# A change to a kernel

A Trainium2 kernel in Tile. Each change is traced through the code before it is run; then its result is given, and at the end why.

## The inputs

From the reference program:

~~~python
D_MODEL = 1024
BATCH = 1
SEQ = 256
DEPTH = 2
EPS = 1e-6
ROPE_THETA = 10000.0
NEG_INF = -1e30
D_FF = 2816
N_BRANCH = 3
MIX_WIDTH = 512
MLA_HEADS = 8
MLA_Q_RANK = 256
MLA_KV_RANK = 128
MLA_NOPE = 64
MLA_ROPE = 32
MLA_V = 64
MLA_QK = MLA_NOPE + MLA_ROPE
ATTN_BLOCK_Q = 128
GDN_HEADS = 4
GDN_DK = 128
GDN_DV = 128
GDN_CONV = 4
GDN_CHUNK = 64
MOBA_HEADS = 8
MOBA_DH = 64
MOBA_BLOCK = 256
MOBA_TOPK = 3
MOBA_QCHUNK = 64
IN_SPLITS = (
    MLA_Q_RANK,
    MLA_KV_RANK,
    MLA_ROPE,
    GDN_HEADS * GDN_DK,
    GDN_HEADS * GDN_DK,
    GDN_HEADS * GDN_DV,
    GDN_HEADS,
    GDN_HEADS,
    GDN_HEADS * GDN_DV,
    3 * MOBA_HEADS * MOBA_DH,
    N_BRANCH * D_MODEL,
)
D_IN = sum(IN_SPLITS)
SC_GROUPS = 8
SC_WIDTH = 512
SC_WIDTH_CONV = 3
CF_GROUPS = 8
CF_WIDTH = 512
CF_WIDTH_CONV = 31
EV_IN = 3 * SC_WIDTH + 2 * CF_WIDTH
EV_OUT_IN = SC_WIDTH + CF_WIDTH
LRU_HEADS = 8
LRU_WIDTH = 512
LRU_BLOCK = LRU_WIDTH // LRU_HEADS
LRU_CONV = 4
LRU_C = 8.0
def setup_inputs(seed=0):
    out = dict(first_inputs(seed))
    for name, value in second_inputs(seed + 1).items():
        if name != "x":
            out[name + "_2"] = value
    return out
def setup_inputs(seed=0):
    import zlib
    import numpy as np
    out = dict(_drawn_inputs(seed))
    spreads = {}
    factors = {'ffa_norm': 2.938,
     'mla_cq_norm': 8.0,
     'mla_ckv_norm': 8.0,
     'mla_q_norm': 8.0,
     'mla_k_norm': 8.0,
     'gdn_out_norm': 4.845,
     'moba_q_norm': 8.0,
     'moba_k_norm': 8.0,
     'ffb_norm': 3.761,
     'ev_cf_conv_b_2': 20.542,
     'ev_cf_ln_g_2': 21.388,
     'ev_cf_ln_b_2': 64.0,
     'od_lru_conv_b_2': 200.0,
     'od_lru_ba_2': 200.0,
     'od_lru_bx_2': 200.0,
     'od_q_norm_g_2': 143.672,
     'od_k_norm_g_2': 154.743,
     'ffn_conv_b_2': 64.0,
     'mix_norm_g_2': 2.86,
     'ffn_norm_g_2': 8.0,
     'od_lru_wa_2': 47.504,
     'od_lru_wx_2': 29.104,
     'od_lru_lam_2': 48.304,
     'od_lru_conv_w_2': 8.0}
    for name, (base, spread) in spreads.items():
        noise = np.random.default_rng([zlib.crc32(name.encode()), seed]).standard_normal(out[name].shape)
        drawn = base * np.exp(spread * noise) if base else spread * noise
        out[name] = jnp.asarray(drawn.astype(out[name].dtype))
    for name, factor in factors.items():
        out[name] = (out[name] * factor).astype(out[name].dtype)
    return out
~~~

## The kernel

This version passes the check below. Parts that the changes do not touch are left out, as marked.

~~~python
from contextlib import ExitStack
import numpy as np
import concourse.bass as bass
import concourse.tile as tile
from concourse import mybir
from concourse._compat import with_exitstack
F32 = mybir.dt.float32
F32R = mybir.dt.float32r
I32 = mybir.dt.int32
AF = mybir.ActivationFunctionType
OP = mybir.AluOpType
AX = mybir.AxisListType.X
S, D, DFF = 256, 1024, 2816
KD, KF = D // 128, DFF // 128
EPS = 1e-6
NEG = -1e30
MAGIC = float(0x5F3759DF)
DILS = ((128, 1), (512, 4), (2048, 16))
DOWN_KT = (8, 7, 7)
WMAX = 2048
WPIECE = 1024
EV = [12, 2.0, 2.0]
RATIO = [2.0, 1.25, 1.2, 1.65, 0.75, 1.75, 1.1]
def _runs(*spans):
    return [[(c, c + 256)] for a, b in spans for c in range(a, b, 256)]
def _mixed(*starts):
    return [[(c, c + 256)] for c in starts]
_FF_IN = _mixed(*(o + c * 256 for c in range(11) for o in (0, DFF)))
_OUT = _runs((0, D))
def _rows(chunks, *kts):
    cuts = [(sum(kts[:i]), k) for i, k in enumerate(kts)]
    return [(c, cut) for c in chunks for cut in cuts]
STREAMS = {
# ... lines 34 to 51 left out
W_MOBA, W_GDN, W_Z, W_GATES = 2, 8, 14, 16
def _pack(w, chunks):
    layers, n = w.shape[0], w.shape[-1]
    w = w.reshape(layers, -1, 128, n)
    parts = []
    for l in range(layers):
        for pieces, (k0, kk) in chunks:
            v = np.concatenate([w[l, k0:k0 + kk, :, a:b] for a, b in pieces], axis=2)
            parts.append(v.transpose(1, 0, 2).reshape(-1))
    return np.concatenate(parts)
def _lay_out_params(inp):
    cols = []
    def chan(a):
        a = np.asarray(a).reshape(-1, 128)
        cols.append(a.T)
    def taps(a):
        k, c = a.shape
        cols.append(a.reshape(k, c // 128, 128).transpose(2, 1, 0).reshape(128, -1))
    def row(a):
        cols.append(np.broadcast_to(np.asarray(a).reshape(1, -1), (128, np.asarray(a).size)))
    def pad(a):
        c = np.zeros((128, 1), np.float32)
        c[:a.size, 0] = a
        cols.append(c)
    at = {}
    def put(name, f, a):
        at[name] = sum(c.shape[1] for c in cols)
        f(a)
# ... lines 80 to 82 left out
    for l in range(2):
# ... lines 84 to 88 left out
        for nm in ("moba_q_norm", "moba_k_norm", "gdn_a_log", "gdn_dt_bias"):
            put(f"{nm}{l}", row, inp[nm][l])
        put(f"gdn_conv{l}", taps, inp["gdn_conv"][l])
        put(f"gdn_out_norm{l}", chan, inp["gdn_out_norm"][l])
        put(f"mix2_norm{l}", chan, inp["mix_norm_g_2"][l])
        put(f"ffn_norm{l}", chan, inp["ffn_norm_g_2"][l])
        put(f"ffn_conv_w{l}", taps, inp["ffn_conv_w_2"][l])
        put(f"ffn_conv_b{l}", chan, inp["ffn_conv_b_2"][l])
    put("sc_conv", taps, inp["ev_sc_conv_w_2"][0])
    put("cf_conv", taps, inp["ev_cf_conv_w_2"][0])
    put("cf_b", chan, inp["ev_cf_conv_b_2"])
    put("ln_g", chan, inp["ev_cf_ln_g_2"])
    put("ln_b", chan, inp["ev_cf_ln_b_2"])
    put("lru_conv", taps, inp["od_lru_conv_w_2"][0])
    put("lru_conv_b", chan, inp["od_lru_conv_b_2"])
    put("lru_ba", chan, inp["od_lru_ba_2"])
# ... lines 105 to 109 left out
def _constants():
# ... lines 111 to 113 left out
    def put(name, a):
        at[name] = sum(c.shape[1] for c in cols)
        cols.append(np.asarray(a, f).reshape(128, -1))
    put("ident", np.eye(128))
    same = (i[:, None] // 64) == (i[None, :] // 64)
    put("U", same & (i[:, None] <= i[None, :]))
# ... lines 120 to 140 left out
def _all(gen):
    while True:
        try:
            next(gen)
        except StopIteration as e:
            return e.value
def _mix(main, fill, ratio):
    due = 0.0
    while True:
        try:
            next(main)
        except StopIteration as e:
            return e.value
        due += ratio
        while due >= 1:
            due -= 1
            next(fill, None)
def _weave(*gens):
    gens = list(gens)
    while gens:
        for g in list(gens):
            try:
                next(g)
            except StopIteration:
                gens.remove(g)
                continue
            yield
class _Net:
    def __init__(self, ctx, tc, w, x, params, consts, lru, out, pat, cat, np_, nc_):
# ... lines 170 to 172 left out
        P = lambda name, bufs, **kw: ctx.enter_context(tc.tile_pool(name=name, bufs=bufs, **kw))
# ... lines 174 to 182 left out
        self.P = self.keep.tile([128, self.n_params], F32, name="P")
        self.C = self.keep.tile([128, self.cat["dil0"]], F32, name="C")
    def par(self, name, n, off=0):
        a = self.pat[name] + off
        return self.P[:, a:a + n]
    def con(self, name, n, off=0):
        a = self.cat[name] + off
        return self.C[:, a:a + n]
    def ps(self, name="pm"):
        return self.misc.tile([128, 512], F32, tag="pm", name=name)
    def pa(self, name="pa"):
        return self.acc.tile([128, 512], F32, tag="pa", name=name)
    def chunk(self, name, i):
# ... lines 196 to 204 left out
        st = self.wst.tile([128, WMAX], F32, tag="st", name="st")
# ... lines 206 to 209 left out
        for k0 in range(0, kt, step):
# ... lines 211 to 213 left out
            hi = self.whl.tile([128, WPIECE], F32R, tag="whi", name="whi")
            lo = self.whl.tile([128, WPIECE], F32R, tag="wlo", name="wlo")
# ... lines 216 to 220 left out
    def mm3(self, out, a, b, start, stop, **kw):
        mm = self.nc.tensor.matmul
        mm(out, a[0], b[0], start=start, stop=False, **kw)
        mm(out, a[0], b[1], start=False, stop=False, **kw)
        mm(out, a[1], b[0], start=False, stop=stop, **kw)
    def split(self, hi, lo, src, scale=None):
        nc = self.nc
        if scale is None:
            nc.scalar.activation(hi, src, AF.Copy)
            nc.vector.tensor_tensor(lo, src, hi.bitcast(F32), op=OP.subtract)
        else:
            nc.scalar.activation(hi, src, AF.Copy, scale=scale)
            nc.vector.scalar_tensor_tensor(lo, src, scale, hi.bitcast(F32), op0=OP.mult, op1=OP.subtract)
    def rsqrt(self, v, n, name="rs"):
        nc = self.nc
        y = self.tiny.tile([128, n], F32, tag=f"y{n}", name=name)
        nh = self.tiny.tile([128, n], F32, tag=f"nh{n}", name=name + "h")
        t = self.tiny.tile([128, n], F32, tag=f"t{n}", name=name + "t")
# ... lines 239 to 247 left out
    def softplus(self, dst, x, n):
        nc = self.nc
        T = lambda nm: self.tiny.tile([128, n], F32, tag=f"sp{nm}{n}", name=nm)
# ... lines 251 to 263 left out
    def rows(self, cols, name):
        nc = self.nc
        p = self.ps("prow")
        for t in range(2):
            nc.tensor.matmul(p[:, t * 128:(t + 1) * 128], cols[:, t:t + 1].to_broadcast([128, 128]),
                             self.ident, start=True, stop=True)
        r = self.nrm.tile([128, S], F32, tag="R", bufs=2, name=name)
        nc.vector.tensor_copy(r, p[:, :S])
        return r
    def norm_begin(self, gain):
        self.xh = self.nrm.tile([128, KD, S], F32R, tag="xh", name="xh")
        self.xl = self.nrm.tile([128, KD, S], F32R, tag="xl", name="xl")
        self.sq = self.nrm.tile([128, S], F32, tag="sqacc", bufs=2, name="sqacc")
        self.gain = gain
    def norm_block(self, m):
        nc = self.nc
        xm = self.x[:, m, :]
        self.split(self.xh[:, m, :], self.xl[:, m, :], xm, self.gain[:, m:m + 1])
        if m == 0:
            nc.scalar.activation(self.sq, xm, AF.Square)
        else:
            q = self.tiny.tile([128, S], F32, tag="sqm", bufs=2, name="sqm")
            nc.scalar.activation(q, xm, AF.Square)
            nc.vector.tensor_tensor(self.sq, self.sq, q, op=OP.add)
    def stats(self):
        nc = self.nc
        p = self.ps("pst")
        for t in range(2):
            nc.tensor.matmul(p[:, t:t + 1], self.sq[:, t * 128:(t + 1) * 128], self.ones[:, 0:1],
                             start=True, stop=True)
        v = self.tiny.tile([128, 2], F32, tag="vms", name="vms")
        nc.vector.tensor_scalar(v, p[:, 0:2], 1.0 / D, EPS, op0=OP.mult, op1=OP.add)
        y = self.rsqrt(v, 2, "rx")
        self.rc = self.nrm.tile([128, 2], F32, tag="rc", bufs=2, name="rc")
        nc.vector.tensor_copy(self.rc, y)
        self.R = self.rows(self.rc, "R")
    def xs(self, k):
        return self.xh[:, k, :], self.xl[:, k, :]
    def gather_T(self, p, xs, pieces, first, last, col=0, blocks=2):
        for k0, kk, hi, lo in pieces:
            for b in range(blocks):
                c = slice(col + b * 128, col + (b + 1) * 128)
                for k in range(kk):
                    self.mm3(p[:, b * S:(b + 1) * S], (hi[:, k, c], lo[:, k, c]), xs(k0 + k),
                             first == k0 + k and b == 0, last == k0 + k, skip_group_check=True)
                yield
    def gather_nat(self, p, xs, pieces, first, last, cols):
        for k0, kk, hi, lo in pieces:
            for t in range(2):
                for k in range(kk):
                    x = [a[:, t * 128:(t + 1) * 128] for a in xs(k0 + k)]
                    self.mm3(p[:, t * cols:(t + 1) * cols], x, (hi[:, k, :], lo[:, k, :]),
                             first == k0 + k and t == 0, last == k0 + k, skip_group_check=True)
                yield
    def proj_T(self, name, i, nm="pp"):
        p = self.pa(nm)
        yield from self.gather_T(p, self.xs, self.chunk(name, i), 0, KD - 1)
        return p
    def proj_nat(self, name, i, cols, nm="pn"):
        p = self.pa(nm)
        yield from self.gather_nat(p, self.xs, self.chunk(name, i), 0, KD - 1, cols)
        return p
    def Rb(self, n=2, R=None):
        return (self.R if R is None else R).unsqueeze(1).to_broadcast([128, n, S])
    def residual(self, gain, name, layer, kts, xs, scale=None):
        if gain is not None:
            self.norm_begin(gain)
        R = self.R
        for c in range(4):
            p = self.pa("pr")
            k0 = 0
            for j, kk in enumerate(kts):
                pieces = self.chunk(name, (layer * 4 + c) * len(kts) + j)
                _all(self.gather_T(p, lambda k: xs(k0 + k), pieces, -k0, sum(kts) - 1 - k0))
                k0 += kk
            self.update(gain, c, p, R, scale)
    def update(self, gain, c, p, R=None, scale=None):
        nc = self.nc
        dst = self.out.rearrange("(k p) s -> p k s", p=128)
        for b in range(2):
# ... lines 344 to 347 left out
            else:
                t = self.dx.tile([128, S], F32, name="dx")
# ... lines 350 to 355 left out
    def start(self, gain, weights):
        nc = self.nc
        dma = nc.sync.dma_start
        self.x = self.keep.tile([128, KD, S], F32, name="x")
        self.ident = self.con("ident", 128)
        self.ones = self.keep.tile([128, 128], F32, name="ones")
# ... lines 362 to 375 left out
    def ffn(self, gate, up, down, layer, scale, gain, conv=None):
        nc = self.nc
        v2 = lambda a: a.rearrange("p (b s) -> p b s", b=2)
        with ExitStack() as ctx:
            big = ctx.enter_context(self.tc.tile_pool(name="ffg", bufs=1))
            wk = ctx.enter_context(self.tc.tile_pool(name="ffw", bufs=2))
            self.dx = wk
            gh = big.tile([128, KF, S], F32R, name="gh")
            gl = big.tile([128, KF, S], F32R, name="gl")
            for c in range(11):
# ... lines 386 to 389 left out
                z = wk.tile([128, 2, S + 2], F32, tag="z", name="z")
# ... lines 391 to 393 left out
                else:
# ... lines 395 to 397 left out
                    zz = wk.tile([128, 2, S], F32, tag="zc", name="zc")
                    for b in range(2):
                        m = 2 * c + b
                        W = lambda k: cw[:, 3 * m + k:3 * m + k + 1]
# ... lines 402 to 405 left out
                th = wk.tile([128, 2, S], F32, tag="th", name="th")
# ... lines 407 to 410 left out
                g = wk.tile([128, 2, S], F32, tag="g", name="g")
# ... lines 412 to 414 left out
    def attend_p(self, at, qT, kT, sc, nsc):
        nc = self.nc
        L = self.ps("pL")
        nc.tensor.matmul(L[:, 0:128], qT[:, 0:128], kT[:, 0:128], start=True, stop=True)
        nc.tensor.matmul(L[:, 128:384], qT[:, 128:256], kT, start=True, stop=True)
        pr = at.tile([128, 384], F32, tag="pr", bufs=3, name="pr")
        mx = self.tiny.tile([128, 2], F32, tag="mx", name="mx")
        sm = self.tiny.tile([128, 2], F32, tag="sm", name="sm")
# ... lines 423 to 436 left out
    def attend_o(self, at, pr, vs, oT):
        nc = self.nc
        pt = self.ps("pPT")
        for j in range(3):
            nc.tensor.transpose(pt[:, j * 128:(j + 1) * 128], pr[:, j * 128:(j + 1) * 128], self.ident)
        PT = at.tile([128, 384], F32, tag="PT", bufs=2, name="PT")
        nc.scalar.activation(PT, pt[:, :384], AF.Copy)
        yield
        nc.tensor.matmul(oT, vs[0], PT[:, 0:256], start=True, stop=False, skip_group_check=True)
        nc.tensor.matmul(oT[:, 128:256], vs[1], PT[:, 256:384], start=False, stop=True, skip_group_check=True)
        yield
# ... lines 448 to 451 left out
        def first(h):
            pr[h] = self.attend_p(at, *T[h // 2][h % 2], sc[:, h, :], nsc[:, h, :])
# ... lines 454 to 472 left out
    def rope(self, at, x, heads, d, tabs, t):
        nc = self.nc
        h = d // 2
        bc = lambda a: a[:, t, :].unsqueeze(1).to_broadcast([128, heads, d])
        m1, m2 = (self.work(at, heads * d).rearrange("p (h d) -> p h d", h=heads) for _ in range(2))
        nc.gpsimd.tensor_tensor(m1, x, bc(tabs[0]), op=OP.mult)
        nc.gpsimd.tensor_tensor(m2, x, bc(tabs[1]), op=OP.mult)
        nc.vector.tensor_tensor(x[:, :, 0:h], m1[:, :, 0:h], m2[:, :, h:d], op=OP.add)
        nc.vector.tensor_tensor(x[:, :, h:d], m1[:, :, h:d], m2[:, :, 0:h], op=OP.add)
    def rope_tables(self, pool, gain, d, name):
        out = []
        for nm in ("cos", "sin"):
            t = pool.tile([128, 2, d], F32, name=f"{name}{nm}")
            self.nc.gpsimd.tensor_tensor(t, self.con(f"{nm}{d}", 2 * d).rearrange("p (t d) -> p t d", t=2),
                                         gain.unsqueeze(1).to_broadcast([128, 2, d]), op=OP.mult)
            out.append(t)
        return out
    def mixer(self, l, gain):
        pool = lambda ctx, name, bufs, **kw: ctx.enter_context(
            self.tc.tile_pool(name=name, bufs=bufs, reuse_waits="tile", **kw))
        with ExitStack() as ctx:
            big = pool(ctx, "mxb", 1)
            mg = big.tile([128, KD, S], F32, name="mg")
# ... lines 496 to 498 left out
            with ExitStack() as c2:
                at = pool(c2, "mxa", 1)
                csb = self.mla_c(l, at)
                def fill():
                    got[1] = yield from self.gdn_conv(l, gy, at, 1)
                    got["scal"] = yield from self.gdn_gates(l, big, csb)
                    got["sz"] = yield from self.gdn_z(l, big, at)
                    got["gate0"] = []
                    for c in range(2):
                        yield from self.gates(l, big, got["gate0"], 0, c)
                    for i in (0, 2):
                        got[i] = yield from self.gdn_conv(l, gy, at, i)
                f = fill()
                with ExitStack() as c3:
                    aq = pool(c3, "mxq", 1, side="right")
                    q, k, v = (aq.tile([128, 2, n], F32, name=f"a{nm}") for nm, n in (("q", 768), ("k", 768), ("v", 1024)))
# ... lines 515 to 517 left out
                    z = [am.tile([128, 2, 512], F32, name=f"m{nm}") for nm in "qkv"]
# ... lines 519 to 523 left out
                def keys():
                    yield from f
                    yield from self.merge(l, big, mg, 0, got["gate0"], brs[0])
                    yield from _weave(prep(), self.gates(l, big, got["gate2"], 2, 0))
                def prep():
                    got["D"] = self.gdn_decay(gk, got["scal"])
                    got["keys"] = yield from self.gdn_keys(gk, at, got[1], got["D"][0])
# ... lines 531 to 534 left out
            with ExitStack() as c2:
# ... lines 536 to 538 left out
                tiles = lambda nm, n=512: [gp.tile([128, n], F32, name=f"{nm}{t}") for t in range(2)]
                out = (gp.tile([128, 2, 4, 256], F32, name="wq"), tiles("kbe"), tiles("kde"), tiles("vb"),
                       tiles("qkt", 256))
                us = tiles("us")
                def rest():
                    yield from self.gates(l, big, got["gate2"], 2, 1)
                    yield from self.merge(l, big, mg, 2, got["gate2"], brs[2])
                    got["gate1"] = []
                    for c in range(2):
                        yield from self.gates(l, big, got["gate1"], 1, c)
                rest = rest()
                with self.tc.manual_schedule(engines={mybir.EngineType.PE}):
                    with ExitStack() as c3:
                        wk = pool(c3, "mxh", 1)
                        side = self.gdn_rest(out, wk, got, scal, got["D"][1], kn, knT)
                        M = _mix(self.gdn_invert(pool(c3, "mxi", 2), A), _weave(side, rest), RATIO[4])
# ... lines 555 to 560 left out
            with ExitStack() as c2:
                mp = pool(c2, "mxm", 1)
                mh = mp.tile([128, KD, S], F32R, name="mh")
                ml = mp.tile([128, KD, S], F32R, name="ml")
                _all(self.merge(l, big, mg, 1, got["gate1"], brs[1], (mh, ml)))
                self.residual(gain, "w_out", l, (8,), lambda k: (mh[:, k, :], ml[:, k, :]))
    def gates(self, l, big, out, n, c):
        nc = self.nc
        th = big.tile([128, 4, S], F32, tag="gate", bufs=2, name="gate")
        for b in range(2):
            p = yield from self.proj_T("w_in", 28 * l + W_GATES + 4 * n + 2 * c + b, "pga")
            v = th[:, 2 * b:2 * b + 2, :]
            nc.vector.tensor_tensor(v, p.rearrange("p (b s) -> p b s", b=2), self.Rb(), op=OP.mult)
            nc.scalar.activation(v, v, AF.Tanh, scale=0.5)
        out.append(th)
# ... lines 576 to 596 left out
    def branch_out(self, big):
        return [big.tile([128, 4, S], F32R, tag=f"br{e}", bufs=2, name=f"br{e}") for e in "hl"]
    def mla_c(self, l, big):
        nc = self.nc
        csb = big.tile([128, 2, 424], F32, name="csb")
        ps = [_all(self.proj_nat("w_in", 28 * l + c, 212, "pc")) for c in range(2)]
        self.stats()
        for c in range(2):
            for t in range(2):
                nc.scalar.activation(csb[:, t, c * 212:(c + 1) * 212], ps[c][:, t * 212:(t + 1) * 212], AF.Copy,
                                     scale=self.rc[:, t:t + 1])
        return csb
    def work(self, at, n=512, name="work"):
        return at.tile([128, 512], F32, tag="work", bufs=3, name=name)[:, :n]
    def mla_qkv(self, l, at, tmp, csb, q, kn, kv):
        nc = self.nc
        ss = self.tiny.tile([128, 2, 2], F32, tag="ss4", name="ss4")
# ... lines 614 to 617 left out
        v = self.tiny.tile([128, 2, 2], F32, tag="v4", name="v4")
# ... lines 619 to 621 left out
        cn = tmp.tile([128, 2, 384], F32, name="cn")
# ... lines 623 to 627 left out
        ch = tmp.tile([128, 3, S], F32R, name="ch")
        cl = tmp.tile([128, 3, S], F32R, name="cl")
# ... lines 630 to 638 left out
        v2 = self.tiny.tile([128, 2, 16], F32, tag="v32", name="v32")
        sr = self.tiny.tile([128, 2], F32, tag="sr", name="sr")
# ... lines 641 to 684 left out
        gqk = at.tile([128, 1], F32, name="gqk")
# ... lines 686 to 689 left out
    def scales(self, at, r, s):
        nc = self.nc
        sc = at.tile([128, 8, 2], F32, tag="scl", bufs=2, name="scl")
        nsc = at.tile([128, 8, 2], F32, tag="nscl", bufs=2, name="nscl")
        rq = r[:, :, 0:8].rearrange("p t h -> p h t")
        nc.vector.tensor_scalar(sc, rq, s, None, op0=OP.mult)
        nc.vector.tensor_scalar(nsc, rq, -s, None, op0=OP.mult)
        return sc, nsc
    def mla_heads(self, at, q, kn, kv, gqk):
        nc = self.nc
        def qk(j):
            qT, kT = (at.tile([128, 2, S], F32, tag=f"{n}T", bufs=2, name=f"{n}T") for n in "qk")
            pq, pk = self.ps("pqT"), self.ps("pkT")
            for p, z in ((pq, q), (pk, kn)):
                for e in range(2):
                    h = 2 * j + e
                    for t in range(2):
                        nc.tensor.transpose(p[0:96, (2 * e + t) * 128:(2 * e + t + 1) * 128],
                                            z[:, t, h * 96:(h + 1) * 96], self.ident)
            nc.scalar.activation(qT[0:96], pq[0:96].rearrange("p (e s) -> p e s", e=2), AF.Copy, scale=gqk[0:96, 0:1])
            nc.vector.tensor_copy(kT[0:96], pk[0:96].rearrange("p (e s) -> p e s", e=2))
            return [(qT[0:96, e, :], kT[0:96, e, :]) for e in range(2)]
        return qk, lambda h, t: kv[:, t, h * 128 + 64:(h + 1) * 128]
    def nat_heads(self, dst, p, cols):
        for t in range(2):
            self.nc.scalar.activation(dst[:, t, :], p[:, t * cols:(t + 1) * cols], AF.Copy, scale=self.rc[:, t:t + 1])
    def moba_proj(self, l, z):
        for i in range(3):
            for c in range(2):
                p = yield from self.proj_nat("w_in", 28 * l + W_MOBA + 2 * i + c, 256, "pmq")
                self.nat_heads(z[i][:, :, c * 256:(c + 1) * 256], p, 256)
    def moba_qk(self, l, at, q, k):
# ... lines 722 to 724 left out
        ss = self.tiny.tile([128, 2, 16], F32, tag="v32", name="v32b")
# ... lines 726 to 738 left out
    def moba_heads(self, at, q, k, v):
        nc = self.nc
        def qk(j):
            T = at.tile([128, 2, S], F32, tag="qT", bufs=2, name="qkT")
            p = self.ps("pqkT")
            for i, z in enumerate((q, k)):
                for t in range(2):
                    nc.tensor.transpose(p[:, (2 * i + t) * 128:(2 * i + t + 1) * 128],
                                        z[:, t, j * 128:(j + 1) * 128], self.ident)
            nc.vector.tensor_copy(T, p.rearrange("p (e s) -> p e s", e=2))
            return [(T[64 * e:64 * e + 64, 0, :], T[64 * e:64 * e + 64, 1, :]) for e in range(2)]
        return qk, lambda h, t: v[:, t, h * 64:(h + 1) * 64]
    def gdn_gates(self, l, gp, csb):
        nc = self.nc
        T = lambda n, nm: gp.tile([128, 2, n], F32, name=nm)
# ... lines 754 to 763 left out
        gm = gp.tile([128, 2, 2, 4], F32, name="gm")
# ... lines 765 to 779 left out
        egl = gp.tile([128, 4, 4], F32, name="egl")
        nc.scalar.activation(egl.rearrange("p c h -> p (c h)"), p[:, 16:32], AF.Exp)
        return beta, g, gc, egc, egd, egl
    def gdn_decay(self, gp, scal):
# ... lines 784 to 788 left out
        Dt = gp.tile([128, 8, 64], F32, name="Dt")
        Dn = gp.tile([128, 8, 64], F32, name="Dn")
# ... lines 791 to 796 left out
        nc.scalar.activation(Dn, Dn, AF.Exp, scale=-1.0)
# ... lines 798 to 801 left out
    def gdn_conv(self, l, big, wk, i):
        nc = self.nc
        y = big.tile([128, 4, S], F32, name=f"gy{i}")
        for c in range(2):
            p = yield from self.proj_T("w_in", 28 * l + W_GDN + 2 * i + c, "pgd")
            z = wk.tile([128, 2, S + 3], F32, tag="gz", name="gz")
# ... lines 808 to 810 left out
            for b in range(2):
                m = 4 * i + 2 * c + b
                W = lambda k: self.par(f"gdn_conv{l}", 1, 4 * m + k)
# ... lines 814 to 817 left out
            th = wk.tile([128, 2, S], F32, tag="gth", name="gth")
# ... lines 819 to 821 left out
    def gdn_keys(self, gk, at, raw, Dn):
# ... lines 823 to 825 left out
        ss = self.tiny.tile([128, 8], F32, tag="ss8", name="ss8")
# ... lines 827 to 836 left out
        for t in range(2):
            kn.append(gk.tile([128, 512], F32, name=f"kn{t}"))
            nc.vector.tensor_tensor(h4(kn[t]), h4(ps[t]), bch(r[:, 4 * t:4 * t + 4]), op=OP.mult)
            yield
        for t in range(2):
            p = self.transposes("pgkT", lambda h: kn[t][:, h * 128:(h + 1) * 128])
            knT.append(gk.tile([128, 512], F32, name=f"knT{t}"))
            nc.scalar.activation(knT[t], p, AF.Copy)
            yield
        for t in range(2):
            p = self.ps("pA")
            self.inner(p, knT[t], knT[t])
            A.append(gk.tile([128, 256], F32, name=f"A{t}"))
# ... lines 850 to 853 left out
    def transposes(self, nm, src):
        p = self.ps(nm)
        for h in range(4):
            self.nc.tensor.transpose(p[:, h * 128:(h + 1) * 128], src(h), self.ident)
        return p
    def inner(self, p, a, b):
        for h in range(4):
            for c in range(2):
                s = slice(h * 128 + c * 64, h * 128 + c * 64 + 64)
                self.nc.tensor.matmul(p[64 * c:64 * c + 64, h * 64:h * 64 + 64], a[:, s], b[:, s],
                                      start=True, stop=True)
    def gdn_rest(self, out, wk, raw, scal, Dt, kn, knT):
# ... lines 866 to 870 left out
        W = lambda nm: wk.tile([128, 512], F32, tag="gw", bufs=2, name=nm)
        f = self.tiny.tile([128, 2, 2, 4], F32, tag="gf", name="gf")
        ss = self.tiny.tile([128, 8], F32, tag="ss8", name="ssq")
# ... lines 874 to 884 left out
        for t in range(2):
            qn.append(wk.tile([128, 512], F32, name=f"qn{t}"))
# ... lines 887 to 906 left out
        for t in range(2):
            p = self.transposes("pgqd", lambda h: qn[t][:, h * 128:(h + 1) * 128])
            nc.scalar.activation(wq[:, t, :, 64:192], h4(p), AF.Copy)
            yield
    def gdn_invert(self, wk, A):
# ... lines 912 to 915 left out
        W = lambda nm, **kw: wk.tile([128, 256], F32, tag=nm, name=nm, **kw)
        def blocks(out, lhsT, rhs):
            for h in range(4):
                for c in range(2):
                    s = slice(h * 64, h * 64 + 64)
                    nc.tensor.matmul(out[half(c), s], lhsT[half(c), s], rhs(h, c), start=True, stop=True)
        sub = lambda a: lambda h, c: a[half(c), h * 64:h * 64 + 64]
        ident = wk.tile([128, 64], F32, tag="eye", bufs=1, name="eye")
        for c in range(2):
            nc.gpsimd.tensor_copy(ident[half(c), :], self.ident[half(c), half(c)])
        def level(t, n):
            F = W(f"gF{t}")
            nc.gpsimd.tensor_tensor(h4(F), h4(A[t]), bcm(self.con(f"lev{n}", 64)), op=OP.mult)
            return F
        N, M, T2 = [None, None], [None, None], [None, None]
        F = [level(t, 0) for t in range(2)]
        for t in range(2):
            N[t], M[t] = W(f"gN{t}"), W(f"gM{t}")
            p = self.ps("pF1")
            blocks(p, F[t], lambda h, c: self.ident[half(c), half(c)])
            nc.gpsimd.tensor_tensor(h4(N[t]), bcm(ident), h4(F[t]), op=OP.subtract)
            nc.vector.tensor_tensor(h4(M[t]), bcm(ident), h4(p[:, :256]), op=OP.subtract)
            yield
        for n in range(1, 6):
            F = [level(t, n) for t in range(2)]
            for t in range(2):
                p = self.ps("pT2")
                blocks(p, F[t], sub(M[t]))
                T2[t] = W(f"gT2{t}", bufs=1)
                nc.scalar.activation(T2[t], p[:, :256], AF.Copy)
                yield
            for t in range(2):
# ... lines 948 to 960 left out
    def gdn_solve(self, out, us, M):
# ... lines 962 to 964 left out
        for t in range(2):
            for c in range(2):
# ... lines 967 to 970 left out
                nc.scalar.activation(wq[:, t, :, 192 * c:192 * c + 64],
                                     p[:, :256].rearrange("p (h s) -> p h s", h=4), AF.Copy)
            p = self.ps("pu")
            for h in range(4):
                for c in range(2):
                    nc.tensor.matmul(p[half(c), h * 128:(h + 1) * 128], M[t][half(c), h * 64:h * 64 + 64],
                                     vb[t][half(c), h * 128:(h + 1) * 128], start=True, stop=True)
            nc.scalar.activation(us[t], p, AF.Copy)
            yield
    def gdn_scan(self, big, wk, scal, out, us, sz):
# ... lines 981 to 986 left out
        W = lambda nm, **kw: wk.tile([128, 512], F32, tag=nm, name=nm, **kw)
# ... lines 988 to 990 left out
        def norm(on):
            junk = W("gj")
            nc.scalar.activation(junk, on, AF.Square)
            ss = self.tiny.tile([128, 4], F32, tag="sso", name="sso")
            nc.vector.reduce_sum(ss, h4(junk), axis=AX)
            nc.vector.tensor_scalar(ss, ss, 1.0 / 128, EPS, op0=OP.mult, op1=OP.add)
            r = self.rsqrt(ss, 4, "ro")
            nc.vector.tensor_tensor(h4(on), h4(on), bch(r), op=OP.mult)
            return on
        def finish(t, on):
            p4 = h4(self.transposes("pon", lambda h: on[:, h * 128:(h + 1) * 128]))
            og = h4(W("gj"))
            for i in range(2):
                nc.vector.tensor_tensor(og[:, :, half(i)], p4[:, :, half(1 - i)],
                                        sz[:, :, t * 128 + 64 * i:t * 128 + 64 * i + 64], op=OP.mult)
            self.split(oh[:, :, t * 128:(t + 1) * 128], ol[:, :, t * 128:(t + 1) * 128], og)
        for c in range(4):
# ... lines 1008 to 1033 left out
            for h in range(4):
                cc = slice(h * 128, (h + 1) * 128)
                mm(po[orow, cc], qkT[t][wr, h * 64:h * 64 + 64], vn[wr, cc],
                   start=(c == 0 and h == 0), stop=True, skip_group_check=True)
            nc.scalar.activation(on[orow, :], po[orow, :], AF.Copy)
            yield
            if c == 1:
                ons = [norm(on)]
            if c == 2:
                finish(0, ons[0])
                yield
        r = norm(on)
        for _ in range(4):
            yield
# ... lines 1048 to 1050 left out
    def gdn_z(self, l, big, wk):
        nc = self.nc
        sz = big.tile([128, 4, S], F32, name="sz")
        g = self.par(f"gdn_out_norm{l}", 1)
        for c in range(2):
            p = yield from self.proj_T("w_in", 28 * l + W_Z + c, "pz")
            v = sz[:, 2 * c:2 * c + 2, :]
            nc.vector.tensor_tensor(v, p.rearrange("p (b s) -> p b s", b=2), self.Rb(), op=OP.mult)
            th = wk.tile([128, 2, S], F32, tag="gth", name="zt")
# ... lines 1060 to 1063 left out
    def even(self, gain):
        nc = self.nc
        v2 = lambda a: a.rearrange("p (b s) -> p b s", b=2)
        taps, on_pe = 31, EV[0]
        with ExitStack() as ctx:
            big = ctx.enter_context(self.tc.tile_pool(name="evb", bufs=1))
            wk = ctx.enter_context(self.tc.tile_pool(name="evw", bufs=2))
            yh = big.tile([128, 8, S], F32R, name="yh")
            yl = big.tile([128, 8, S], F32R, name="yl")
            u = big.tile([128, 4, S + taps - 1], F32, name="u")
            nc.gpsimd.memset(u[:, :, 0:taps - 1], 0.0)
            cv = big.tile([128, 4, S], F32, name="cv")
            cw = big.tile([128, 4 * taps], F32, name="cw")
            nc.scalar.activation(cw, self.par("cf_conv", 4 * taps), AF.Copy, scale=0.5)
            CW = lambda b, k: cw[:, taps * b + k:taps * b + k + 1]
            def glu(c):
                p1 = yield from self.proj_T("ev_w_in_2", 6 + c, "pa")
                p = yield from self.proj_T("ev_w_in_2", 8 + c, "pg")
                if c == 0:
                    self.stats()
                a = wk.tile([128, 2, S], F32, tag="ua", name="ua")
                z = wk.tile([128, 2, S], F32, tag="z", name="z")
                nc.vector.tensor_tensor(z, v2(p), self.Rb(), op=OP.mult)
                nc.vector.tensor_tensor(a, v2(p1), self.Rb(), op=OP.mult)
                nc.scalar.activation(z, z, AF.Tanh, scale=0.5)
                nc.vector.scalar_tensor_tensor(u[:, 2 * c:2 * c + 2, taps - 1:], z, 1.0, a, op0=OP.add, op1=OP.mult)
            begun = []
            def conv_pe(b):
                p = self.ps("pcv")
                for k in range(on_pe):
                    dg = wk.tile([128, 128], F32, tag="dg", bufs=4, name="dg")
                    nc.scalar.activation(dg, self.ident, AF.Copy, scale=CW(b, k))
                    nc.tensor.matmul(p[:, :S], dg, u[:, b, k:k + S], start=(k == 0), stop=(k == on_pe - 1))
                    if k % 3 == 2:
                        yield
                nc.scalar.activation(cv[:, b, :], p[:, :S], AF.Identity, bias=self.par("cf_b", 1, b))
                begun.append(b)
                yield
            def conv_dve(b):
                while b + 1 not in begun:
                    yield
                for k in range(on_pe, taps):
                    for m in (b, b + 1):
                        nc.vector.scalar_tensor_tensor(cv[:, m, :], u[:, m, k:k + S], CW(m, k), cv[:, m, :],
                                                       op0=OP.mult, op1=OP.add)
                    yield
            def short(c):
                pc = yield from self.proj_T("ev_w_in_2", 2 + c, "pc")
                cx = wk.tile([128, 2, S + 2], F32, tag="cx", name="cx")
                nc.gpsimd.memset(cx[:, :, 0:2], 0.0)
                t1 = wk.tile([128, 2, S], F32, tag="t1", name="t1")
                nc.vector.tensor_tensor(t1, v2(pc), self.Rb(R=RR), op=OP.mult)
                px = yield from self.proj_T("ev_w_in_2", 4 + c, "px")
                nc.vector.tensor_tensor(cx[:, :, 2:], v2(px), t1, op=OP.mult)
                cs = wk.tile([128, 2, S], F32, tag="cs", name="cs")
                for b in range(2):
                    W = lambda k: self.par("sc_conv", 1, 3 * (2 * c + b) + k)
                    nc.scalar.activation(cs[:, b, :], cx[:, b, 2:], AF.Copy, scale=W(2))
                    for k in (1, 0):
                        nc.vector.scalar_tensor_tensor(cs[:, b, :], cx[:, b, k:k + S], W(k), cs[:, b, :],
                                                       op0=OP.mult, op1=OP.add)
                nc.gpsimd.tensor_tensor(cs, cs, self.Rb(), op=OP.mult)
                pb = yield from self.proj_T("ev_w_in_2", c, "pb")
                y = wk.tile([128, 2, S], F32, tag="y", name="y")
                nc.vector.tensor_tensor(y, v2(pb), cs, op=OP.mult)
                self.split(yh[:, 2 * c:2 * c + 2, :], yl[:, 2 * c:2 * c + 2, :], y)
            ys = lambda k: (yh[:, k, :], yl[:, k, :])
            ps = []
            def norm():
                pm = self.ps("pmean")
                for k in range(4):
                    nc.tensor.matmul(pm[:, :S], self.ones, cv[:, k, :], start=(k == 0), stop=(k == 3))
                mean = wk.tile([128, S], F32, tag="mean", name="mean")
                nc.scalar.activation(mean, pm[:, :S], AF.Copy, scale=1.0 / 512)
                nc.vector.tensor_tensor(cv, cv, mean.unsqueeze(1).to_broadcast([128, 4, S]), op=OP.subtract)
                yield
                sq = big.tile([128, 4, S], F32, name="sq")
                nc.scalar.activation(sq, cv, AF.Square)
                yield
                p = self.ps("pvar")
                for t in range(2):
                    for k in range(4):
                        nc.tensor.matmul(p[:, t:t + 1], sq[:, k, t * 128:(t + 1) * 128], self.ones[:, 0:1],
                                         start=(k == 0), stop=(k == 3))
                v = self.tiny.tile([128, 2], F32, tag="vms", name="vln")
                nc.vector.tensor_scalar(v, p[:, 0:2], 1.0 / 512, EPS, op0=OP.mult, op1=OP.add)
                r = self.rsqrt(v, 2, "rln")
                yield
                RL = self.rows(r, "RL")
                yield
                for b2 in range(2):
                    vv = cv[:, 2 * b2:2 * b2 + 2, :]
                    nc.vector.tensor_tensor(vv, vv, self.Rb(R=RL), op=OP.mult)
                    for b in range(2):
                        m = 2 * b2 + b
                        nc.vector.tensor_scalar(cv[:, m, :], cv[:, m, :], self.par("ln_g", 1, m),
                                                self.par("ln_b", 1, m), op0=OP.mult, op1=OP.add)
                    th = wk.tile([128, 2, S], F32, tag="th", name="th")
                    nc.scalar.activation(th, vv, AF.Tanh, scale=0.5)
                    nc.vector.scalar_tensor_tensor(th, th, 1.0, vv, op0=OP.add, op1=OP.mult)
                    self.split(yh[:, 4 + 2 * b2:6 + 2 * b2, :], yl[:, 4 + 2 * b2:6 + 2 * b2, :], th, 0.5)
                    yield
            def chain(*gens):
                for g in gens:
                    yield from g
            _all(glu(0))
            RR = big.tile([128, S], F32, name="RR")
            nc.vector.tensor_tensor(RR, self.R, self.R, op=OP.mult)
            fill = chain(_weave(chain(*(conv_pe(b) for b in range(4))), chain(conv_dve(0), conv_dve(2))), norm())
            _mix(chain(glu(1), short(0), short(1)), fill, EV[1])
            _all(fill)
            self.norm_begin(gain)
            for j, k0 in enumerate((4, 0)):
                for c in range(4):
                    if j == 0:
                        ps.append(self.pa("pr"))
                    _all(self.gather_T(ps[c], lambda k: ys(k0 + k), self.chunk("ev_w_out_2", 4 * j + c), -4 * j,
                                       7 - 4 * j))
                    if j == 1:
                        self.update(gain, c, ps[c])
    def odd(self, gain):
        nc = self.nc
        v2 = lambda a: a.rearrange("p (b s) -> p b s", b=2)
        with ExitStack() as ctx:
            big = ctx.enter_context(self.tc.tile_pool(name="odb", bufs=1))
            wk = ctx.enter_context(self.tc.tile_pool(name="odw", bufs=2))
            yh = big.tile([128, 6, S], F32R, name="yh")
            yl = big.tile([128, 6, S], F32R, name="yl")
            B = lambda nm: big.tile([128, 4, S], F32, name=nm)
            wa, wx = (big.tile([128, 4, 128], F32, name=nm) for nm in ("wa", "wx"))
# ... lines 1194 to 1198 left out
            dil = big.tile([128, 1152], F32, name="dil")
# ... lines 1200 to 1203 left out
            for c in range(2):
                p = ps[c]
                z = wk.tile([128, 2, S + 3], F32, tag="lz", name="lz")
                nc.gpsimd.memset(z[:, :, 0:3], 0.0)
                nc.vector.tensor_tensor(z[:, :, 3:], v2(p), self.Rb(), op=OP.mult)
                for b in range(2):
                    m = 2 * c + b
                    W = lambda k: self.par("lru_conv", 1, 4 * m + k)
                    nc.scalar.activation(xc[:, m, :], z[:, b, 3:], AF.Identity, scale=W(3),
                                         bias=self.par("lru_conv_b", 1, m))
                    for k in (2, 1, 0):
                        nc.vector.scalar_tensor_tensor(xc[:, m, :], z[:, b, k:k + S], W(k), xc[:, m, :],
                                                       op0=OP.mult, op1=OP.add)
            q, k, v = (big.tile([128, 3, 2, 256], F32, name=nm) for nm in "qkv")
            gqk = big.tile([128, 1], F32, name="gqk")
            nc.vector.scalar_tensor_tensor(gqk, self.par("od_q_norm_g_2", 1), 0.125, self.par("od_k_norm_g_2", 1),
                                           op0=OP.mult, op1=OP.mult)
            qT = big.tile([128, 3, 2, S], F32, name="qT")
            kT = big.tile([128, 3, 2, S], F32, name="kT")
            for i, z in enumerate((q, k, v)):
                for g in range(3):
# ... lines 1225 to 1229 left out
                    junk = wk.tile([128, 512], F32, tag="junk", name="junk")
                    jv = junk.rearrange("p (a d) -> p a d", d=64)
                    nc.scalar.activation(jv, zz, AF.Square)
                    ss = self.tiny.tile([128, 8], F32, tag="ss8", name="ssd")
# ... lines 1234 to 1238 left out
                    for j in range(2):
                        for t in range(2):
                            nc.tensor.transpose(p[:, (2 * j + t) * 128:(2 * j + t + 1) * 128],
                                                z[:, g, t, j * 128:(j + 1) * 128], self.ident)
                    if i == 0:
                        nc.scalar.activation(qT[:, g], v2(p), AF.Copy, scale=gqk[:, 0:1])
                    else:
                        nc.scalar.activation(kT[:, g], v2(p), AF.Copy)
            self.dil_attn(wk, dil, qT, kT, v, yh, yl)
            self.lru_core(big, wk, xc, wa, wx, yh, yl)
# ... lines 1249 to 1256 left out
    def dil_attn(self, wk, dil, qT, kT, v, yh, yl):
        nc = self.nc
        for j in range(2):
            po = self.ps("pdo")
            for e in range(2):
                h = 2 * j + e
                r = slice(64 * e, 64 * e + 64)
                pr = wk.tile([128, 1152], F32, tag="dpr", name="dpr")
                mx = self.tiny.tile([128, 4], F32, tag="dmx", name="dmx")
                sm = self.tiny.tile([128, 2], F32, tag="sm", name="dsm")
                Q = lambda g, t: qT[r, g, j, t * 128:(t + 1) * 128]
                L = self.ps("pdL0")
# ... lines 1269 to 1274 left out
                L = self.ps("pdL1")
# ... lines 1276 to 1278 left out
                L = self.ps("pdL2")
# ... lines 1280 to 1283 left out
                for t, c in enumerate((slice(0, 384), slice(384, 1152))):
                    nc.scalar.activation(pr[:, c], pr[:, c], AF.Exp, bias=mx[:, t:t + 1], accum_out=sm[:, t:t + 1])
                nc.vector.reciprocal(sm, sm)
                for t, c in enumerate((slice(0, 384), slice(384, 1152))):
                    nc.vector.tensor_scalar(pr[:, c], pr[:, c], sm[:, t:t + 1], None, op0=OP.mult)
                for g in range(3):
                    p = self.ps("pdPT")
                    srcs = (g * 128, 384 + g * 256, 384 + g * 256 + 128)
                    for n, s in enumerate(srcs):
                        nc.tensor.transpose(p[:, n * 128:(n + 1) * 128], pr[:, s:s + 128], self.ident)
                    PT = wk.tile([128, 384], F32, tag="dPT", bufs=3, name="dPT")
                    nc.scalar.activation(PT, p[:, :384], AF.Copy)
                    vs = [v[:, g, t, h * 64:(h + 1) * 64] for t in range(2)]
                    nc.tensor.matmul(po[r, 0:256], vs[0], PT[:, 0:256], start=(g == 0), stop=False,
# ... lines 1298 to 1301 left out
    def lru_core(self, big, wk, xc, wa, wx, yh, yl):
        nc = self.nc
        v2 = lambda a: a.rearrange("p (b s) -> p b s", b=2)
        B = lambda nm: big.tile([128, 4, S], F32, name=nm)
        sp = big.tile([128, 4], F32, name="spl")
        nl = big.tile([128, 4], F32, name="nl")
        nc.vector.tensor_scalar(nl, self.par("lru_lam", 4), -1.0, None, op0=OP.mult)
        self.softplus(sp, nl, 4)
        nc.vector.tensor_scalar(sp, sp, -8.0, None, op0=OP.mult)
        nb = big.tile([128, 8], F32, name="nb")
        nc.vector.tensor_scalar(nb[:, 0:4], self.par("lru_ba", 4), -1.0, None, op0=OP.mult)
        nc.vector.tensor_scalar(nb[:, 4:8], self.par("lru_bx", 4), 0.5, None, op0=OP.mult)
        a, bt, m2 = B("la"), B("lb"), B("lm")
        for c in range(2):
# ... lines 1316 to 1321 left out
            r = wk.tile([128, 2, S], F32, tag="lr", name="lr")
# ... lines 1323 to 1329 left out
            for b in range(2):
                m = 2 * c + b
                nc.scalar.activation(a[:, m, :], r[:, b, :], AF.Exp, scale=sp[:, m:m + 1])
                nc.scalar.activation(m2[:, m, :], r[:, b, :], AF.Tanh, scale=sp[:, m:m + 1])
                nc.scalar.activation(bt[:, m, :], pi[:, b * S:(b + 1) * S], AF.Tanh, scale=0.5, bias=nb[:, 4 + m:5 + m])
            sq = wk.tile([128, 2, S], F32, tag="lsq", name="lsq")
            nc.gpsimd.tensor_tensor(sq, a[:, v, :], a[:, v, :], op=OP.mult)
# ... lines 1337 to 1345 left out
        for c in range(2):
            p = _all(self.proj_T("od_w_in_2", 2 + c, "plg"))
            z = wk.tile([128, 2, S], F32, tag="lg", name="lg")
            u = wk.tile([128, 2, S], F32, tag="lu", name="lu")
            nc.vector.tensor_tensor(z, v2(p), self.Rb(), op=OP.mult)
            nc.gpsimd.tensor_tensor(u, z, z, op=OP.mult)
            nc.vector.tensor_scalar(u, u, 0.044715, 1.0, op0=OP.mult, op1=OP.add)
# ... lines 1353 to 1357 left out
    def run(self):
        G = lambda nm: self.par(nm, KD)
        def swiglu(nm, l, gain):
            w = lambda o: lambda c: (f"{nm}_w_in", 22 * l + 2 * c + o)
            self.ffn(w(0), w(1), f"{nm}_w_out", l, 0.5, gain)
        def conv_glu(l, gain):
            w = lambda nm: lambda c: (f"ffn_w_{nm}_2", 11 * l + c)
            self.ffn(w("gate"), w("up"), "ffn_w_down_2", l, 1.0, gain,
                     (self.par(f"ffn_conv_w{l}", 3 * KF), self.par(f"ffn_conv_b{l}", KF)))
# ... lines 1367 to 1375 left out
_OUT_SHAPE = (D, S)
def _emit(nc, shapes, n_params, n_consts, pat, cat, phases=None):
    def dram(name, shape, kind="ExternalInput"):
        return nc.dram_tensor(name, shape, F32, kind=kind).ap()
    w = {k: dram(f"in_{k}_dram", shapes[k]) for k in STREAMS}
    x = dram("in_x_dram", shapes["x"])
    params = dram("in_params_dram", (128, n_params))
    consts = dram("in_consts_dram", (128, n_consts))
    lru = [dram(f"in_{k}_dram", shapes[k]) for k in ("od_lru_wa_2", "od_lru_wx_2")]
    out = dram("out_0_dram", _OUT_SHAPE, "ExternalOutput")
    with tile.TileContext(nc) as tc, ExitStack() as ctx:
        net = _Net(ctx, tc, w, x, params, consts, lru, out, pat, cat, n_params, n_consts)
        (phases or _Net.run)(net)
def _prepare(inputs):
    inp = {k: np.asarray(v) for k, v in inputs.items()}
    arrays = {f"in_{k}_dram": _pack(inp[k], v) for k, v in STREAMS.items()}
    arrays["in_x_dram"] = np.ascontiguousarray(inp["x"][0].T)
    for k in ("od_lru_wa_2", "od_lru_wx_2"):
        arrays[f"in_{k}_dram"] = np.ascontiguousarray(inp[k])
    pat, params = _lay_out_params(inp)
    cat, consts = _constants()
    arrays["in_params_dram"] = np.ascontiguousarray(params)
    arrays["in_consts_dram"] = np.ascontiguousarray(consts)
    return arrays, pat, cat
def kernel(**inputs):
    import concourse.bacc as _bacc
    from concourse.bass_utils import run_bass_kernel_spmd as _run
    arrays, pat, cat = _prepare(inputs)
    shapes = {k[3:-5]: a.shape for k, a in arrays.items()}
    nc = _bacc.Bacc("TRN2", target_bir_lowering=False, num_devices=1)
    _emit(nc, shapes, arrays["in_params_dram"].shape[1], arrays["in_consts_dram"].shape[1], pat, cat)
    r = _run(nc, [arrays], core_ids=[0])
    return np.ascontiguousarray(r.results[0]["out_0_dram"].T)[None]
~~~

## The check

Each version is built for the chip and then run in the instruction-level simulator with its race detector on. The run must end, and the outputs must be finite and agree with the reference within bounds. A version can fail by a data race, a semaphore race, a deadlock, NaN or inf, wrong values, a read of memory that it has not written, or a refusal by the build. The simulator fills memory that was never written with NaN and refuses most reads of bytes that still belong to an earlier tile. Tile gives a tile its slot at its first write; tiles of one tag take their slots in the order in which the code first writes them, while other ready work may be reordered; a deadlock over slots is found when the kernel is built.

## Change 1, to the kernel above

~~~diff
--- before.py
+++ after.py
@@ -19,7 +19,7 @@
 DOWN_KT = (8, 7, 7)
 WMAX = 2048
 WPIECE = 1024
-EV = [12, 2.0, 2.0]
+EV = [10, 4.0]
 RATIO = [2.0, 1.25, 1.2, 1.65, 0.75, 1.75, 1.1]
 def _runs(*spans):
     return [[(c, c + 256)] for a, b in spans for c in range(a, b, 256)]
@@ -1087,26 +1087,31 @@
                 nc.vector.tensor_tensor(a, v2(p1), self.Rb(), op=OP.mult)
                 nc.scalar.activation(z, z, AF.Tanh, scale=0.5)
                 nc.vector.scalar_tensor_tensor(u[:, 2 * c:2 * c + 2, taps - 1:], z, 1.0, a, op0=OP.add, op1=OP.mult)
-            begun = []
+            pcv = {}
             def conv_pe(b):
                 p = self.ps("pcv")
-                for k in range(on_pe):
-                    dg = wk.tile([128, 128], F32, tag="dg", bufs=4, name="dg")
-                    nc.scalar.activation(dg, self.ident, AF.Copy, scale=CW(b, k))
-                    nc.tensor.matmul(p[:, :S], dg, u[:, b, k:k + S], start=(k == 0), stop=(k == on_pe - 1))
-                    if k % 3 == 2:
-                        yield
-                nc.scalar.activation(cv[:, b, :], p[:, :S], AF.Identity, bias=self.par("cf_b", 1, b))
-                begun.append(b)
-                yield
+                for e in range(2):
+                    for k in range(on_pe):
+                        dg = wk.tile([128, 128], F32, tag="dg", bufs=4, name="dg")
+                        nc.scalar.activation(dg, self.ident, AF.Copy, scale=CW(b + e, k))
+                        nc.tensor.matmul(p[:, e * S:(e + 1) * S], dg, u[:, b + e, k:k + S], start=(k == 0),
+                                         stop=(k == on_pe - 1))
+                        if k % 3 == 2:
+                            yield
+                pcv[b] = p
             def conv_dve(b):
-                while b + 1 not in begun:
-                    yield
-                for k in range(on_pe, taps):
+                for m in (b, b + 1):
+                    nc.scalar.activation(cv[:, m, :], u[:, m, taps - 1:], AF.Identity, scale=CW(m, taps - 1),
+                                         bias=self.par("cf_b", 1, m))
+                for k in range(on_pe, taps - 1):
                     for m in (b, b + 1):
                         nc.vector.scalar_tensor_tensor(cv[:, m, :], u[:, m, k:k + S], CW(m, k), cv[:, m, :],
                                                        op0=OP.mult, op1=OP.add)
+                    if k % 2:
+                        yield
+                while b not in pcv:
                     yield
+                nc.vector.tensor_tensor(cv[:, b:b + 2, :], cv[:, b:b + 2, :], v2(pcv[b]), op=OP.add)
             def short(c):
                 pc = yield from self.proj_T("ev_w_in_2", 2 + c, "pc")
                 cx = wk.tile([128, 2, S + 2], F32, tag="cx", name="cx")
@@ -1169,7 +1174,7 @@
             _all(glu(0))
             RR = big.tile([128, S], F32, name="RR")
             nc.vector.tensor_tensor(RR, self.R, self.R, op=OP.mult)
-            fill = chain(_weave(chain(*(conv_pe(b) for b in range(4))), chain(conv_dve(0), conv_dve(2))), norm())
+            fill = chain(_weave(*(chain(conv(0), conv(2)) for conv in (conv_pe, conv_dve))), norm())
             _mix(chain(glu(1), short(0), short(1)), fill, EV[1])
             _all(fill)
             self.norm_begin(gain)
~~~

### Trace

1. The diff, hunk by hunk.
 - `EV = [10, 4.0]`: `on_pe` goes from 12 to 10, and the fill ratio that `_mix` gets goes from 2.0 to 4.0. `EV[2]` disappears.
 - `conv_pe(b)`: one `pm` tile (`pcv`, [128, 512]) now holds two channel blocks, b and b+1, in column halves. It reads `u[:, b + e, k:k + S]`, uses tag `dg`, and no longer writes `cv`. It ends with `pcv[b] = p`.
 - `conv_dve(b)`: an activation starts `cv` from tap 30 with the bias, taps 10 to 29 run on Vector, and PSUM is added at the end. The wait on `begun` is gone; a wait on `pcv` stands before the last add.
 - `fill`: the chains become `conv(0), conv(2)` for both kinds, woven together.

2. `EV`. The printed uses are `EV[0]` and `EV[1]`, so both indices exist in the two-entry list. No printed line reads `EV[2]`.

3. Taps. The PE covers k = 0..9 and Vector covers `range(10, 30)`, which is 10..29. The activation covers `u[:, m, 30:]` with `CW(m, 30)`, which is k = 30 with width 286 - 30 = 256. That is 10 + 20 + 1 = 31 taps, each once. The bias enters once. The sum is complete.

4. PSUM in `conv_pe`. Is the second group in one bank harmful? Half e=0 runs k = 0..9 with start at k=0 and stop at k=9, and only then does e=1 start over columns 256..511. The Trainium skill's PSUM page states that a `first_mm` clears the bits of the whole bank and not the data, and that only a later non-first matmul onto the first half would be hurt. No such matmul follows for e=0, so columns 0..255 keep their sum. The width is 512 fp32, exactly one bank.

5. New operands. `nc.vector.tensor_tensor(cv[...], cv[...], v2(pcv[b]))` has one PSUM input and one SBUF input, with shapes [128, 2, 256] on both sides; the one-PSUM-input rule is kept. The activation takes `scale=CW(...)` and `bias=par(...)` as [128, 1] pointers, the form the old code used for the bias and that `short` uses for the scale. These are legal.

6. Slots of `pm`. `pcv[0]` stays live until the last line of `conv_dve(0)`, while `conv_pe(2)` takes a second `pm`. Could slots run out? The buffer count of that pool sits in left-out lines of `__init__`. In code order the reader of `pcv[0]` depends only on `cv` and `u`, and `pmean` comes after both conv chains. `dil_attn` writes `po` at g = 0 and again at g = 1 from a `PT` copied out of a new `pm` tile, so `po` is held while that tile is taken, and at least two slots exist. Two held tiles fit.

7. Who writes `u`, and when in code order? `memset(u[:, :, 0:30], 0.0)` covers the first 30 columns of all four blocks. The rest comes from `u[:, 2 * c:2 * c + 2, taps - 1:]` in `glu(c)`. `_all(glu(0))` writes blocks 0 and 1 before the fill starts. Blocks 2 and 3 are written by `glu(1)`, which is the main stream of `_mix`. Does the fill reach block 2 before `glu(1)` has written it? The old wait on `begun` never concerned `u`; only pacing kept the two apart.

8. Length of `glu(1)`. Each `proj_T` covers k = 0..7 (`last` is `KD - 1`) with two 128-column blocks, so 256 columns per k. A piece sits in a `WPIECE` = 1024 tile, which holds at most 4 k. That gives at least 2 pieces, and `gather_T` yields once per piece and block, so at least 4 yields per projection. Two projections give at least 8 yields. The statement that writes `u[:, 2:4, 30:]` is executed only on main's 9th `next` or later. `chunk` is partly left out, but smaller pieces would only raise this number.

9. Pace of the old fill, for comparison. Each `conv_pe(b)` with 12 taps yielded after k = 2, 5, 8, 11 and once at the end, 5 times. Blocks 0 and 1 took 10 advances, so `conv_pe(2)` began on advance 11. `_weave` alternates and yields after each advance, so this was fill step 21. At ratio 2.0 that follows main's 11th `next`, later than the 9th. The write came first.

10. Pace of the new fill. `conv_pe(0)` yields after k = 2, 5, 8 for e=0 and again for e=1, 6 times. Its 7th advance runs k=9 of e=1, sets `pcv[0] = p`, and the chain goes straight on into `conv_pe(2)`, whose k = 0, 1, 2 are issued before the next yield. PE advances are fill steps 1, 3, 5, 7, 9, 11, 13, so the 7th is step 13. The Vector chain cannot drop out earlier, since `conv_dve(0)` has yields at k = 11, 13, ..., 29, ten of them.

11. Placing step 13 in `_mix`. Main `next` 1 is followed by steps 1..4, `next` 2 by 5..8, `next` 3 by 9..12, and `next` 4 by 13..16. So the matmul with `u[:, 2, 0:256]` is traced after main's 4th `next`, when `glu(1)` has only finished the fourth piece-block of its first projection. The write stands at `next` 9. At that point only columns 0..29 of block 2 have been written, by the memset; columns 30..255 have not.

12. Does anything repair the order? Tile derives dependencies from the order in which accesses are traced. A read traced before the write becomes a write-after-read edge: the later `glu(1)` write waits for the read, never the reverse. Scheduling therefore cannot put the write first. `u` is a single tile of a pool with `bufs=1`, opened in `even`; its bytes in block 2 past column 30 either were never written or hold an earlier tile's data.

13. The remaining reader. `conv_dve(2)` starts after `conv_dve(0)` has returned: ten yields, then advance 11 adds `pcv[0]`, already set at step 13, and moves on. Advance 11 is fill step 22, after main's 6th `next`. Its activation on `u[:, 2, 30:]` is also ahead of `next` 9, a second early read of the same unwritten columns.

14. Weighing. The tap split, bank use and operands close. The fault is the pace: with 6 yields instead of 10 before block 2 and a ratio of 4, the matmuls of `conv_pe(2)` read `u` block 2 about five main steps before `glu(1)` writes it, on every schedule. The simulator should stop on that matmul as a read of unwritten or foreign bytes, ahead of any NaN reaching an output. The forecast is a failure by such a read.

Verdict before the run: it reads memory that it has not written, or goes out of bounds (chance of passing: 3 in 100).

### Result

The version read memory that it had not written, or went out of bounds.

~~~text
RuntimeError: Attempt to read data for sbuf tensor u_16871 (id: 1948) accessed memory that's potentially conflicting with
  - gh_14718 (line 383, 
~~~

## Trying a fix

Step 11 found it, and step 13 the second early reader: `u_16871` (id 1948) is read in block 2 where bytes still belong to `gh_14718` from `ffn`. The message is cut after line 383. Both readers must wait for `glu(1)`, whatever the ratio.

~~~diff
--- before.py
+++ after.py
@@ -1088,6 +1088,10 @@
                 nc.scalar.activation(z, z, AF.Tanh, scale=0.5)
                 nc.vector.scalar_tensor_tensor(u[:, 2 * c:2 * c + 2, taps - 1:], z, 1.0, a, op0=OP.add, op1=OP.mult)
+                filled.append(2 * c)
+            filled = []
             pcv = {}
             def conv_pe(b):
+                while b not in filled:
+                    yield
                 p = self.ps("pcv")
                 for e in range(2):
@@ -1101,4 +1105,6 @@
                 pcv[b] = p
             def conv_dve(b):
+                while b not in filled:
+                    yield
                 for m in (b, b + 1):
                     nc.scalar.activation(cv[:, m, :], u[:, m, taps - 1:], AF.Identity, scale=CW(m, taps - 1),
~~~

Block 2 is now traced only after `filled` holds 2, which `glu(1)` appends behind its write of `u`. The loops end: `_mix` keeps advancing main, and `_all(fill)` runs after main is finished. The `pm` tile of `conv_pe(2)` is requested after its wait. Left as risks are the left-out slot count of `pm` and the two column halves in one bank; each half closes before the next starts, so both look sound. Chance of passing: 92 in 100.

The patched version passed the check.

The pass confirms that the reads of `u` block 2 came too early and that the waits on `filled` close the loops without a deadlock; the patched version was not run on a chip. The patch cures the fault and keeps the tap split, the shared bank and the ratio of 4.0. It gives up fill steps that only yield until `glu(1)` has written. The two waits were not tested apart.

## Why change 1 failed

A read gets its data only from a write traced before it, and the printed generators set that order, whatever the scheduler does later. Before the change nothing but pacing protected block 2: `conv_pe(2)` began at fill step 21, after main's eleventh `next`.

A chip would be harmed: the early reads are recorded first, so the write waits behind them and blocks 2 and 3 of the convolution use stale bytes.

The trace in hindsight. Steps 10 and 11 decided it, and they hold on a recount, as do step 9's old order and step 13's second early read.

Step 8 rests on the left-out lines of `chunk`, but the 1024-column piece bounds it to at least eight yields. That lower bound is enough for the early reads of the change. Step 9's claim that the old write came first needs an upper bound as well, of at most ten yields, and for that it leans on the pass of the old version. Step 6 infers two `pm` slots from `dil_attn`. The result settles what step 12 left open, since the bytes belonged to an earlier tile. The printed part of the message names the tile `u` but neither the block nor the reading instruction; those come from the count. The pass of the patched version is consistent with steps 3 to 6, as it keeps the code they weigh.

To carry over. When a change alters the yields or the mixing ratio of interleaved generators, recount at which step each reader of a shared tile is first traced against the step of its writer, since pacing may be all that ordered them.
